# A change to a kernel

A Trainium2 kernel in raw Bass. Each change is traced through the code before it is run; then its result is given, and at the end why.

## The inputs

From the reference program:

~~~python
D_MODEL = 1024
BATCH = 1
SEQ = 512
DEPTH = 2
N_HEADS = 4
HEAD_DIM = D_MODEL // N_HEADS
BLOCK = 128
D_FF = 2816
N_EXPERTS = 8
TOP_K = 2
D_FF_EXPERT = D_FF // 4
PLE_DIM = 256
N_A = DEPTH // 2
N_B = DEPTH - N_A
N_DENSE = (DEPTH + 1) // 2
N_MOE = DEPTH // 2
DEEPNORM_ALPHA = (2.0 * DEPTH) ** 0.25
DEEPNORM_BETA = (8.0 * DEPTH) ** -0.25
FORGET_BIAS_INIT = 2.0
LN_EPS = 1e-5
kernel_name = "yoco_stickbreak_fox_moe_deepnorm"
_drawn_inputs = setup_inputs
def setup_inputs(seed: int = 0) -> dict:
    key = jax.random.key(seed)
    ks = jax.random.split(key, 20)
    d = D_MODEL
    f32 = jnp.float32
    sd = d ** -0.5
    beta = DEEPNORM_BETA
    nrm = lambda k, shape: jax.random.normal(k, shape, f32)
    x = nrm(ks[0], (BATCH, SEQ, d))
    p = nrm(ks[1], (DEPTH, BATCH, SEQ, PLE_DIM))
    qkv_col_scale = jnp.concatenate([jnp.ones((2 * d,), f32), jnp.full((d,), beta, f32)])
    a_w_qkv = nrm(ks[2], (N_A, d, 3 * d)) * sd * qkv_col_scale
    a_w_o = nrm(ks[3], (N_A, d, d)) * sd * beta
    kvf_col_scale = jnp.concatenate([jnp.ones((d,), f32), jnp.full((d,), beta, f32),
                                     jnp.ones((N_HEADS,), f32)])
    kvf_w = nrm(ks[4], (d, 2 * d + N_HEADS)) * sd * kvf_col_scale
    kvf_b_f = FORGET_BIAS_INIT + 0.1 * nrm(ks[5], (N_HEADS,))
    b_w_q = nrm(ks[6], (N_B, d, d)) * sd
    b_w_o = nrm(ks[7], (N_B, d, d)) * sd * beta
    ffn_w_gu = nrm(ks[8], (N_DENSE, d, 2 * D_FF)) * sd
    ffn_w_down = nrm(ks[9], (N_DENSE, D_FF, d)) * (D_FF ** -0.5) * beta
    moe_w_router = nrm(ks[10], (N_MOE, d, N_EXPERTS)) * sd
    moe_w_gu = nrm(ks[11], (N_MOE, N_EXPERTS, d, 2 * D_FF_EXPERT)) * sd
    moe_w_down = nrm(ks[12], (N_MOE, N_EXPERTS, D_FF_EXPERT, d)) * (D_FF_EXPERT ** -0.5) * beta
    ple_w_proj = nrm(ks[13], (DEPTH, PLE_DIM, d)) * (PLE_DIM ** -0.5) * beta
    ple_w_gate = nrm(ks[14], (DEPTH, d, d)) * sd
    ln_g = 1.0 + 0.02 * nrm(ks[15], (DEPTH, 2, d))
    ln_b = 0.02 * nrm(ks[16], (DEPTH, 2, d))
    return {"x": x, "p": p, "a_w_qkv": a_w_qkv, "a_w_o": a_w_o,
            "kvf_w": kvf_w, "kvf_b_f": kvf_b_f, "b_w_q": b_w_q, "b_w_o": b_w_o,
            "ffn_w_gu": ffn_w_gu, "ffn_w_down": ffn_w_down,
            "moe_w_router": moe_w_router, "moe_w_gu": moe_w_gu, "moe_w_down": moe_w_down,
            "ple_w_proj": ple_w_proj, "ple_w_gate": ple_w_gate,
            "ln_g": ln_g, "ln_b": ln_b}
def setup_inputs(seed=0):
    import zlib
    import numpy as np
    out = dict(_drawn_inputs(seed))
    spreads = {}
    factors = {'kvf_b_f': 64.0}
    for name, (base, spread) in spreads.items():
        noise = np.random.default_rng([zlib.crc32(name.encode()), seed]).standard_normal(out[name].shape)
        drawn = base * np.exp(spread * noise) if base else spread * noise
        out[name] = jnp.asarray(drawn.astype(out[name].dtype))
    for name, factor in factors.items():
        out[name] = (out[name] * factor).astype(out[name].dtype)
    return out
~~~

## The kernel

This version passes the check below. Parts that the changes do not touch are left out, as marked.

~~~python
from contextlib import ExitStack
import concourse.bass as bass
from concourse import mybir
F32 = mybir.dt.float32
R32 = mybir.dt.float32r
U32 = mybir.dt.uint32
I32 = mybir.dt.int32
ACT = mybir.ActivationFunctionType
ALU = mybir.AluOpType
AX = mybir.AxisListType
P = 128
SEQ = 512
D = 1024
KD = D // P
TT = SEQ // P
# ... lines 16 to 19 left out
KF = FF // P
NE = 8
FE = 704
FW = 512
FR = FE - FW
KE = -(-FE // P)
FE_LAST = FE - (KE - 1) * P
PD = 256
KP = PD // P
# ... lines 29 to 34 left out
RAW = 4
SPLIT = 2
DEEP = 4
CH = 1536
WID = [SEQ - n * P for n in range(TT)]
OFF = [sum(WID[:n]) for n in range(TT)]
TRI = sum(WID)
PHASES = [
# ... lines 43 to 49 stand in the diff
for _n, (_name, _count, _size) in enumerate(PHASES):
    BASE[_name], SIZE[_name], COUNT[_name] = _at, _size, _count
    NEXT_SIZE[_name] = PHASES[_n + 1][2] if _n + 1 < len(PHASES) else 0
    _at += _count
CHUNKS = _at
assert all(b % RAW == 0 for b in BASE.values())
# ... lines 56 to 69 left out
    return nc.Fori(0, NE, engines=[eng.engine], hint_back_edge=True, head_slot={eng.engine: 0})
L0 = BASE["moe"]
SLOTS = 6
def slot_loads(e, c):
    return (L0 // RAW if c % SLOTS < RAW else 0) + 12 // SLOTS * e + c // SLOTS + 1
# ... lines 75 to 85 stand in the diff
def hidden_tiles(half):
    return slice(0, FW // P) if half == 0 else slice(FW // P, KE)
def out_bank(half, t, n):
    return half * (2 if n <= 2 else 4) + t
def share(t, n):
    return 1 if t < n - 1 else TT - n + 1
DRAINED, _n = {}, 0
for _name in ("q0", "k0", "v0", "o0", "gu", "down", "proj0", "gate0", "q1", "k1", "v1", "o1", "proj1", "turn", "gate1"):
    DRAINED[_name] = _n
    _n += 0 if _name in ("proj0", "proj1", "v0", "v1") else COUNT.get(_name, KD)
OUT_HI, _n = {}, 0
for _name in ("q0", "k0", "gu", "q1", "k1"):
    OUT_HI[_name] = _n
    _n += COUNT[_name]
EARLY = ("q0", "o0", "gu", "gate0", "q1", "o1")
# ... lines 101 to 125 left out
def build(nc, x, p, a_w_qkv, a_w_o, kvf_w, kvf_b_f, b_w_q, b_w_o, ffn_w_gu, ffn_w_down,
          moe_w_router, moe_w_gu, moe_w_down, ple_w_proj, ple_w_gate, ln_g, ln_b, out):
    with ExitStack() as ctx:
# ... lines 129 to 139 left out
        def sem(name):
            return ctx.enter_context(nc.semaphore(name))
        x_exact = sb("x_exact", [P, KD, SEQ])
        work0 = place[0]
        x_hi = sb("x_hi", [P, KD, SEQ], R32)
# ... lines 145 to 148 left out
        ring = raw + [at(f"ring{i}", [P, CH], F32, base + 6 * i * 1024) for i in range(SLOTS - RAW)]
# ... lines 150 to 198 left out
        G = (place[0] + 63) // 64 * 64
        KB = 1024
# ... lines 201 to 217 left out
        he = at("he", [P, TT, KE * P], F32, G + 16 * KB)
# ... lines 219 to 269 left out
        WB = [(m + 1) * P for m in range(TT)]
        OB = [sum(WB[:m]) for m in range(TT)]
        bank = [ctx.enter_context(nc.psum_tensor(f"bank{i}", [P, 512], F32)) for i in range(8)]
        x_dram = nc.dram_tensor("x_dram", (SEQ, D), F32, kind="Internal").ap()
        y_dram = nc.dram_tensor("y_dram", (2 * SEQ + P, D), F32, kind="Internal").ap()
        raw_loaded = [sem(f"raw_loaded{i}") for i in range(SLOTS)]
# ... lines 276 to 283 left out
        chunk_done = sem("chunk_done")
# ... lines 285 to 358 left out
        list_step = sem("list_step")
        list_ready = sem("list_ready")
        indexed = sem("indexed")
        padded = sem("padded")
        packed_moved = sem("packed_moved")
# ... lines 364 to 370 stand in the diff
        xg_hi_ready = sem("xg_hi_ready")
        xg_ready = sem("xg_ready")
        silu_ready = sem("silu_ready")
        he_ready = sem("he_ready")
        he_turned = sem("he_turned")
        het_hi_ready = sem("het_hi_ready")
        het_ready = sem("het_ready")
# ... lines 378 to 405 left out
        def flat(slot, k, n):
            return ring[slot][:, 0:k * n].rearrange("p (k n) -> p k n", k=k)
# ... lines 408 to 411 left out
        def _(sp_eng):
            def slot_free(q, j):
                sp_eng.wait_ge(lo_ready, 4 * q + j - RAW + 1)
            def from_cols(w, col0, k=KD, n=P):
                def step(q, i, j, last):
                    if not isinstance(q, int) or q > 0:
                        slot_free(q, j)
                    sp_eng.dma_start(flat(j, k, n), cols(w, col0 + (RAW * i + j) * n, n)).then_inc(raw_loaded[j], 16)
# ... lines 420 to 429 left out
            def v_step(w, col0):
                wv = w.rearrange("(g k p) n -> g p k n", p=P, g=2)
                def step(q, i, j, last):
                    slot_free(q, j)
                    sp_eng.dma_start(flat(j, 4, 256), wv[j % 2][:, :, bass.ds(col0 + (2 * i + j // 2) * 256, 256)]
                                     ).then_inc(raw_loaded[j], 16)
                return step
            def gu_step(q, i, j, last):
                slot_free(q, j)
                sp_eng.dma_start(flat(j, KD, P), cols(ffn_w_gu[0], (2 * i + j // 2) * P + (j % 2) * FF)
                                 ).then_inc(raw_loaded[j], 16)
            def down_step(q, i, j, last):
                wd = ffn_w_down[0].rearrange("(g k p) n -> g p k n", p=P, g=2)
                slot_free(q, j)
                sp_eng.dma_start(flat(j, KF // 2, P), wd[j % 2][:, :, bass.ds((2 * i + j // 2) * P, P)]
                                 ).then_inc(raw_loaded[j], 16)
# ... lines 446 to 467 left out
            quads(sp_eng, "proj0", from_cols(ple_w_proj[0], 4 * P, KP, P))
# ... lines 469 to 474 left out
            quads(sp_eng, "proj1", from_cols(ple_w_proj[1], 0, KP, 256))
            q0 = BASE["moe"] // RAW
            def raw_free(e, c):
                if c < RAW:
                    sp_eng.wait_ge(lo_ready, L0 - RAW + c + 1)
                elif c < SLOTS:
                    sp_eng.wait_ge(rows_copied, TT)
# ... lines 482 to 503 stand in the diff
                    src = moe_w_down[0][bass.ds(e, 1), r0:r0 + full * P, col:col + 512]
                    s = (8 + c) % SLOTS
                    sp_eng.dma_start(flat(s, 3, 512)[:, 0:full, :], src.rearrange("e (k p) n -> p (e k) n", p=P)
                                     ).then_inc(raw_loaded[s], 16)
                    if c >= 2:
                        src = moe_w_down[0][bass.ds(e, 1), (KE - 1) * P:FE, col:col + 512]
                        sp_eng.dma_start(ring[s][0:FE_LAST, 1024:1536], src.rearrange("e p n -> (e p) n")
                                         ).then_inc(last_loaded[c - 2], 16)
            def load_gate(c):
                if c < SLOTS:
                    raw_free(NE, c)
                else:
                    sp_eng.wait_ge(lo_ready, low_count(NE, c - RAW))
                s = c if c < SLOTS else c - RAW
                rows = ple_w_gate[1][2 * P * (c % RAW):2 * P * (c % RAW + 1), c // RAW * 512:(c // RAW + 1) * 512]
                sp_eng.dma_start(flat(s, 2, 512), rows.rearrange("(k p) n -> p k n", p=P)).then_inc(raw_loaded[s], 16)
# ... lines 520 to 544 left out
        def _(pool):
# ... lines 546 to 557 left out
            for t, op, fill, mult, step in cuts:
                pool.affine_select(out=t[:, :], in_=t[:, :], pattern=[[step, P]], compare_op=op, fill=fill,
                                   base=0, channel_multiplier=mult).then_inc(built, 1)
# ... lines 561 to 577 left out
            def gather_rows(rows, count_e):
                def body(n):
                    for t in range(n):
# ... lines 581 to 583 left out
                        ).then_inc(xg_loaded, 16 * share(t, n))
                by_tiles(pool, count_e, body)
            def gather(e, indexed_to):
                pool.tensor_copy(gather_i[:, :], token_i[:, bass.ds(TT * e, TT)]).then_inc(indexed, 1)
                pool.wait_ge(indexed, indexed_to)
                gather_rows(gather_i, pool.value_load(tiles_i[0:1, bass.ds(e, 1)], min_val=1, max_val=TT))
            def store_rows(e, indexed_to):
                def add_halves(n):
                    if n == 2:
                        y = y_tok[1][0:HALF, :].rearrange("p (k n) -> p k n", n=2 * P)
                        pool.tensor_tensor(y, y, y_rest, ALU.add).then_inc(y_added, 1)
                    else:
                        pool.nop().then_inc(y_added, 1)
                def store(n):
                    for t in range(n):
                        r = HALF if packed(t, n) else P
                        pool.indirect_dma_start(y_dram, bass.IndirectOffsetOnAxis(ap=store_i[0:r, t:t + 1], axis=0),
                                                y_tok[t][0:r, :], None).then_inc(y_stored, 16 * share(t, n))
# ... lines 602 to 624 left out
        def _(pe):
# ... lines 626 to 633 left out
            def expert_weights(e, c):
                pe.wait_ge(lo_ready, low_count(e, c))
# ... lines 636 to 679 left out
            def value_chunk(l, c):
# ... lines 681 to 683 left out
                for t in range(TT):
                    for k in range(4):
                        w, kk = slice(k * 256, (k + 1) * 256), c % 2 * 4 + k
# ... lines 687 to 753 left out
            tiles("q0", x_hi, x_lo, arriving=0, between={3: turn_ln})
            tiles("k0", x_hi, x_lo, ahead=1)
# ... lines 756 to 811 left out
            def down_step(q, i, j, last):
# ... lines 813 to 815 left out
                for k in range(KF // 2):
                    w, kk = slice(k * P, (k + 1) * P), j % 2 * (KF // 2) + k
# ... lines 818 to 938 left out
            def turn_first(e):
                pe.wait_ge(xg_loaded, 16 * TT * e + 16 * TT)
                turn_tile(0).then_inc(first_turned, 1)
            def turn_x(e, count_e):
                def body(n):
                    pe.wait_ge(first_turned, e + 1)
                    pe.nop().then_inc(xg_turned, share(0, n))
                    for t in range(1, n):
                        if t >= 2:
                            pe.wait_ge(xg_ready, TT * e + t - 1)
                        turn_tile(t).then_inc(xg_turned, share(t, n))
                by_tiles(pe, count_e, body)
            q0 = BASE["moe"] // RAW
# ... lines 952 to 971 stand in the diff
                    kk = c // 2 * 3 + k
                    o, m_hi, m_lo = bank[out_bank(c % 2, t, n)][:, :], w_hi[c][:, k * 512:(k + 1) * 512], w_lo[c][:, k * 512:(k + 1) * 512]
                    if packed(t, n):
                        mm = packed_mm(o, het_hi[:, kk, P:2 * P], m_hi, m_lo, kk == 0, kk == KE - 1)
                    else:
                        mm = mm3(o, het_hi[:, kk, t * P:(t + 1) * P], het_lo[:, kk, t * P:(t + 1) * P], m_hi, m_lo,
                                 kk == 0, kk == KE - 1)
                return mm
            def turn_hidden(e, half, n):
# ... lines 981 to 1023 stand in the diff
                        if c == 1:
                            pe.wait_ge(xg_ready, TT * e + 2 * TT)
                        for t in range(n):
                            mm = second_half(t, c, n)
                        mm.then_inc(chunk_done, 1)
                by_tiles(pe, here, body)
            pe.wait_ge(list_ready, 1)
            def turn_all(n):
                for t in range(n):
# ... lines 1033 to 1037 left out
                    if t == 0:
                        mm.then_inc(first_turned, 1)
                        pe.wait_ge(first_turned, 1)
                        pe.nop().then_inc(xg_turned, share(0, n))
                    else:
                        mm.then_inc(xg_turned, share(t, n))
# ... lines 1044 to 1076 left out
        def _(act):
            def split_hi(q, j, n, last64=None):
                act.wait_ge(raw_loaded[j], 16 * (q + 1))
                if not isinstance(q, int) or 4 * q + j >= SPLIT:
                    act.wait_ge(chunk_done, 4 * q + j - 1)
                if last64 is None:
                    act.copy(w_hi[j % 2][:, 0:n], raw[j][:, 0:n]).then_inc(hi_ready, 1)
                else:
                    act.wait_ge(last_loaded[j // 2], last64)
                    act.copy(w_hi[j % 2][:, 0:1024], raw[j][:, 0:1024])
                    act.copy(w_hi[j % 2][0:FE_LAST, 1024:1536], raw[j][0:FE_LAST, 1024:1536]).then_inc(hi_ready, 1)
# ... lines 1088 to 1093 left out
            def deep_ahead(q, i, j):
                if 4 * i + j + DEEP - 1 < COUNT["gate1"]:
                    c = 4 * q + j + DEEP - 1
                    act.wait_ge(raw_loaded[c % RAW], 16 * (c // RAW + 1))
                    act.wait_ge(chunk_done, c + 1 - DEEP)
                    act.copy(w_hi[c % DEEP][:, 0:SIZE["gate1"]], raw[c % RAW][:, 0:SIZE["gate1"]]).then_inc(hi_ready, 1)
            def tiles_hi(name, dst, scale=1.0, between={}):
                def step(q, i, j, last):
                    ahead(name, q, j, last)
                    act.wait_ge(chunk_done, 4 * q + j + 1)
# ... lines 1104 to 1110 left out
            def value_hi(l, g):
                for b in range(2):
                    if b:
                        act.wait_ge(chunk_done, BASE[VALUES[l]] + 2 * g + 2)
# ... lines 1115 to 1118 left out
            def embed_hi(name, j):
                s, c = embed_place(name, j)
                act.wait_ge(raw_loaded[j], 16 * (BASE[name] // RAW + 1))
# ... lines 1122 to 1221 left out
            tiles_hi("q0", q_hi, SCALE)
            tiles_hi("k0", k_hi)
# ... lines 1224 to 1259 left out
            def gu_step(q, i, j, last):
# ... lines 1261 to 1268 left out
                act.wait_ge(chunk_done, 4 * q + j + 1)
                act.activation(h_tmp[j // 2][:, :], bank[j - 1][:, :], ACT.Silu).then_inc(gated, 1)
                act.wait_ge(hidden, m + 1)
                act.copy(h_hi[:, m, :], h_tmp[j // 2][:, :]).then_inc(out_hi, 2)
# ... lines 1273 to 1290 left out
            def turned_b(h, m):
                act.wait_ge(w_turned, TT * h + m + 1)
                src = bank[m][:, 0:WB[m]].rearrange("p (n t) -> p n t", t=P)
                act.copy(wt[:, 0:m + 1, DT * h, m * P:(m + 1) * P], src).then_inc(wt_hi_ready, 1)
# ... lines 1295 to 1311 left out
            def rows_out(j):
                act.wait_ge(chunk_done, BASE["proj1"] + j + 1)
# ... lines 1314 to 1319 left out
            for t in range(TT):
                act.wait_ge(rows_turned, t + 1)
                act.copy(x_rows[:, t, 0:512], bank[ROW_BANKS[t]][:, :])
                act.copy(x_rows[:, t, 512:1024], bank[ROW_BANKS[t] + 1][:, :]).then_inc(rows_copied, 1)
# ... lines 1324 to 1334 left out
            q0 = BASE["moe"] // RAW
# ... lines 1336 to 1338 left out
            def x_high(e, count_e):
                def body(n):
                    for t in range(n):
# ... lines 1342 to 1345 left out
                        w = HALF if packed(t, n) else P
                        for b in range(2):
                            op = act.copy(x_hi[:, 4 * b:4 * b + 4, t * P:t * P + w],
                                          bank[6 - t % 2 * 2 + b][:, :].rearrange("p (k t) -> p k t", t=P)[:, :, 0:w])
                        op.then_inc(xg_hi_ready, share(t, n))
                by_tiles(act, count_e, body)
            def deep_hi(e, c):
                e, c = (e, c) if c < 12 else (e + 1, c - 12)
                j, s = c % DEEP, ring[c % SLOTS]
                act.wait_ge(raw_loaded[c % SLOTS], 16 * slot_loads(e, c))
# ... lines 1356 to 1403 stand in the diff
                    for c in range(2, 4):
                        deep_hi(e, 8 + c + DEEP - 1)
                        act.wait_ge(chunk_done, 4 * q0 + 12 * e + 8 + c + 1)
                        if c == 2:
                            act.wait_ge(y_free, e + 1)
                        for t in range(n):
                            f, b = slice(c % 2 * 512, (c % 2 + 1) * 512), bank[out_bank(c % 2, t, n)]
                            if packed(t, n):
                                act.copy(y_tok[1][0:HALF, f], b[0:HALF, :])
                                act.copy(y_rest[:, c % 2 * 2:c % 2 * 2 + 2, :], b[HALF:P, :].rearrange("p (k n) -> p k n", n=2 * P)
                                         ).then_inc(banks_out, share(t, n))
                            else:
                                act.copy(y_tok[t][:, f], b[:, :]).then_inc(banks_out, share(t, n))
                    if n > 2:
                        act.wait_ge(y_free, e + 2)
                        act.copy(settled[:, :], eps[:, :])
                by_tiles(act, count_e, body)
            act.wait_ge(rows_stored, 16 * TT)
            act.wait_ge(chunk_done, 4 * q0)
            deep_hi(0, 1)
            act.activation(x_back[0][:, :], x_rows[:, 0, :], ACT.Copy, scale=ALPHA).then_inc(x_scaled, 1)
            x_high(0, count(0))
# ... lines 1426 to 1437 stand in the diff
                act.wait_ge(raw_loaded[s], 16 * ((L0 // RAW if s < RAW else 0) + 12 // SLOTS * NE + (1 if c < SLOTS else 2)))
                if c == RAW - 1:
                    act.wait_ge(chunk_done, BASE["gate1"])
                else:
                    act.wait_ge(xg_ready, TT * NE + TT)
                act.copy(gate_hi[c][:, 0:n], ring[s][:, 0:n]).then_inc(hi_ready, 1)
# ... lines 1444 to 1487 left out
        def _(dve):
            def minus(dst, a, b):
                return dve.tensor_tensor(dst, a, b, ALU.subtract)
            def split_lo(q, j, n, last64=False):
                dve.wait_ge(hi_ready, 4 * q + j + 1)
                if last64:
                    minus(w_lo[j % 2][:, 0:1024], raw[j][:, 0:1024], w_hi[j % 2][:, 0:1024].bitcast(F32))
                    minus(w_lo[j % 2][0:FE_LAST, 1024:1536], raw[j][0:FE_LAST, 1024:1536],
                          w_hi[j % 2][0:FE_LAST, 1024:1536].bitcast(F32)).then_inc(lo_ready, 1)
# ... lines 1497 to 1654 left out
            tiles_lo("q0", q_hi, q_lo, SCALE, between={3: copy_ln})
            mask(floor_a)
            tiles_lo("k0", k_hi, k_lo)
# ... lines 1658 to 1758 left out
            def turned_b(h, m):
                dve.wait_ge(wt_hi_ready, TT * h + m + 1)
                src = bank[m][:, 0:WB[m]].rearrange("p (n t) -> p n t", t=P)
# ... lines 1762 to 1805 left out
            dve.tensor_tensor(sel_any[:, 0:TT, :], sel[:, 0, :, :], sel[:, 1, :, :], ALU.add).then_inc(route_step, 1)
# ... lines 1807 to 1813 left out
            dve.tensor_scalar(tiles_f[0][:, 0:NE], counts, float(P), 1.0, ALU.is_gt, ALU.add).then_inc(slot_step, 1)
# ... lines 1815 to 1817 left out
            dve.scalar_tensor_tensor(out=tiles_f[1][:, 0:NE], in0=counts, scalar=1.5 * P, in1=tiles_f[0][:, 0:NE],
                                     op0=ALU.is_gt, op1=ALU.add).then_inc(slot_step, 1)
# ... lines 1820 to 1822 left out
            dve.scalar_tensor_tensor(out=tiles_f[0][:, 0:NE], in0=counts, scalar=3.0 * P, in1=tiles_f[1][:, 0:NE],
                                     op0=ALU.is_gt, op1=ALU.add).then_inc(slot_step, 1)
# ... lines 1825 to 1835 left out
            dve.scalar_tensor_tensor(out=place_d[:, :, :], in0=place_f[:, :, :], scalar=-2.0 * SEQ, in1=part_f[0][:, :, :],
                                     op0=ALU.add, op1=ALU.subtract).then_inc(split_step, 1)
# ... lines 1838 to 1845 left out
            def read_list():
                dve.wait_ge(list_done, 1)
                dve.tensor_scalar(place_c[:, :], bank[6][:, 0:SLOT_TILES], spare[:, 0:1], None, ALU.add).then_inc(list_step, 1)
# ... lines 1849 to 1854 left out
                dve.tensor_tensor(past[0][:, :], past[0][:, :], past[1][:, :], ALU.add).then_inc(list_step, 1)
                dve.wait_ge(list_step, 3)
                dve.tensor_tensor(token_i[:, :], past[0][:, :], place_c[:, :], ALU.add).then_inc(list_ready, 1)
            read_list()
            ahead("proj1", q_proj, 2, False)
            dve.wait_ge(gate_exp, 1)
            dve.tensor_scalar(g_sum[:, :], g_exp[:, :], 1.0, None, ALU.add).then_inc(gate_step, 1)
            dve.wait_ge(gate_step, 1)
            dve.reciprocal(g_one[:, :], g_sum[:, :]).then_inc(gate_step, 1)
            dve.wait_ge(gate_step, 2)
            dve.tensor_tensor(g_two[:, :], g_exp[:, :], g_one[:, :], ALU.mult).then_inc(gate_step, 1)
            ahead("proj1", q_proj, 3, True)
            q0 = BASE["moe"] // RAW
            for t in range(TT):
# ... lines 1869 to 1875 stand in the diff
                def body(n):
                    for t in range(n):
                        dve.wait_ge(xg_hi_ready, TT * e + t + 1)
                        for b in range(2):
                            k, s = slice(4 * b, 4 * b + 4), slice(t * P, (t + 1) * P)
                            src = bank[6 - t % 2 * 2 + b][:, :].rearrange("p (k t) -> p k t", t=P)
                            if packed(t, n):
                                op = low(x_hi[:, k, P + HALF:2 * P], src[:, :, 0:HALF], x_hi[:, k, P:P + HALF])
                            else:
                                op = low(x_lo[:, k, s], src, x_hi[:, k, s])
                        op.then_inc(xg_ready, share(t, n))
                by_tiles(dve, count_e, body)
            def deep_lo(e, c):
                e, c = (e, c) if c < 12 else (e + 1, c - 12)
                j, s = c % DEEP, ring[c % SLOTS]
                dve.wait_ge(hi_ready, L0 + 12 * e + c + 1)
                n = chunk_size(c)
                minus(w_lo[j][:, 0:n], s[:, 0:n], w_hi[j][:, 0:n].bitcast(F32)).then_inc(lo_ready, 1)
            def turned_lo_parts(e, half, n):
# ... lines 1895 to 1901 stand in the diff
                        op = low(het_hi[:, k, P + HALF:2 * P], src[:, :, 0:HALF], het_hi[:, k, P:P + HALF])
                    else:
                        op = low(het_lo[:, k, s], src, het_hi[:, k, s])
# ... lines 1905 to 1946 stand in the diff
            deep_lo(0, 2)
            with experts(nc, dve) as e:
# ... lines 1949 to 1955 stand in the diff
                dve.wait_ge(hi_ready, BASE["gate1"] + c + 1)
                if c >= RAW:
                    dve.wait_ge(lo_ready, low_count(NE, c - RAW))
                minus(gate_lo[c][:, 0:n], ring[c if c < SLOTS else c - RAW][:, 0:n], gate_hi[c][:, 0:n].bitcast(F32)).then_inc(lo_ready, 1)
            def combine(t):
                dve.wait_ge(y_first_loaded[t], 16)
                dve.wait_ge(x_scaled, t + 1)
                dve.scalar_tensor_tensor(out=y_one[:, t, :], in0=y_one[:, t, :], scalar=g_one[:, t:t + 1],
                                         in1=x_back[t][:, :], op0=ALU.mult, op1=ALU.add).then_inc(first_added, 1)
                dve.wait_ge(first_added, t + 1)
                dve.wait_ge(y_loaded[t], 16)
                dve.scalar_tensor_tensor(out=y_two[:, t, :], in0=y_two[:, t, :], scalar=g_two[:, t:t + 1],
                                         in1=y_one[:, t, :], op0=ALU.mult, op1=ALU.add, accum_out=row_stats[:, 0, t:t + 1]
# ... lines 1969 to 1972 left out
            def gain(t):
                dve.wait_ge(centre_ready, t + 1)
                dve.scalar_tensor_tensor(out=y_one[:, t, :], in0=y_two[:, t, :], scalar=row_stats[:, 1, t:t + 1],
                                         in1=g_row[:, :], op0=ALU.add, op1=ALU.mult).then_inc(gained, 1)
            def finish_norm(t):
# ... lines 1978 to 1981 left out
                for h in range(2):
                    f = slice(h * 512, (h + 1) * 512)
                    dve.scalar_tensor_tensor(out=y_two[:, t, f], in0=y_one[:, t, f], scalar=row_stats[:, 4, t:t + 1],
                                             in1=b_row[:, f], op0=ALU.mult, op1=ALU.add).then_inc(x3_ready, 1)
# ... lines 1986 to 1990 left out
            def output(t):
                for h in range(2):
                    f = slice(h * 512, (h + 1) * 512)
                    dve.wait_ge(sig_ready, 2 * t + h + 1)
                    dve.tensor_tensor(y_one[:, t, f], x_back[t][:, f], proj_tok[:, t, f], ALU.mult).then_inc(gate_scaled, 1)
                    dve.wait_ge(gate_scaled, 2 * t + h + 1)
                    dve.tensor_tensor(y_one[:, t, f], y_one[:, t, f], y_two[:, t, f], ALU.add).then_inc(out_ready, 1)
# ... lines 1998 to 2038 left out
~~~

## The check

Each version is built for the chip and then run in the instruction-level simulator with its race detector on. The run must end, and the outputs must be finite and agree with the reference within bounds. A version can fail by a data race, a semaphore race, a deadlock, NaN or inf, wrong values, a read of memory that it has not written, or a refusal by the build. The simulator fills memory that was never written with NaN and refuses most reads of bytes that still belong to an earlier tile.

## Change 1, to the kernel above

~~~diff
--- before.py
+++ after.py
@@ -43,7 +43,7 @@
     ("q0", 8, KD * P), ("k0", 8, KD * P), ("v0", 8, 4 * 256), ("o0", 8, KD * P),
     ("ple0", 4, KP * P), ("gu", 2 * KF, KD * P), ("down", 16, KF // 2 * P), ("proj0", 4, KP * P), ("gate0", 8, KD * P),
     ("q1", 8, KD * P), ("k1", 8, KD * P), ("v1", 8, 4 * 256), ("o1", 8, KD * P),
-    ("proj1", 4, KP * 256), ("moe", NE * 12, CH), ("gate1", 8, KD * P),
+    ("proj1", 4, KP * 256), ("moe", NE * 12, 2 * FE), ("gate1", 8, KD * P),
 ]
 BASE, SIZE, COUNT, NEXT_SIZE = {}, {}, {}, {}
 _at = 0
@@ -75,11 +75,13 @@
 def low_count(e, c):
     return L0 + 12 * e + c + 1
 def chunk_size(c):
-    return (1536, 1536, 1024, 1536, 1536, 1024)[c] if c < 6 else 1536
+    return 2 * FE if c < 8 else 1536
+def up_bank(t, n):
+    return 4 + t if n <= 2 else t
 def rest_bank(t, n):
-    return 2 + t if n <= 2 else t
-def hidden_bank(half, t, n):
-    return 6 + t if half == 0 and n <= 2 else 4 + t
+    return 2 + t if n <= 2 else 4 + t
+def hidden_bank(half, t):
+    return 4 * half + t
 HALF = P // 2
 def packed(t, n):
     return n == 2 and t == 1
@@ -364,7 +366,7 @@
         packed_sum = sem("packed_sum")
         y_added = sem("y_added")
         y_summed = sem("y_summed")
-        rest_loaded = [sem(f"rest_loaded{i}") for i in range(2)]
+        up_done = sem("up_done")
         xg_loaded = sem("xg_loaded")
         first_turned = sem("first_turned")
         xg_turned = sem("xg_turned")
@@ -482,22 +484,14 @@
                 e, c = (e, c - SLOTS) if c >= SLOTS else (e - 1, c + 12 - SLOTS)
                 sp_eng.wait_ge(lo_ready, low_count(e, c))
             with experts(nc, sp_eng) as e:
-                for c in range(6):
-                    k0, nk, col = c % 3 * 3, (3, 3, 2)[c % 3], c // 3 * FE
+                for c in range(8):
+                    k0, col = c % 4 * 2, c // 4 * FE
                     if c == 3:
                         sp_eng.wait_ge(xg_loaded, 16 * TT)
-                    src = moe_w_gu[0][bass.ds(e, 1), k0 * P:(k0 + nk) * P, col:col + FW]
+                    src = moe_w_gu[0][bass.ds(e, 1), k0 * P:(k0 + 2) * P, col:col + FE]
                     raw_free(e, c)
-                    sp_eng.dma_start(flat(c, nk, FW), src.rearrange("e (k p) n -> p (e k) n", p=P)
-                                     ).then_inc(raw_loaded[c], 16)
-                for c in (6, 7):
-                    s, raw_at = c % SLOTS, flat(c % SLOTS, 4, 2 * FR)
-                    src = moe_w_gu[0][bass.ds(e, 1), (c - 6) * 4 * P:(c - 5) * 4 * P, :]
-                    raw_free(e, c)
-                    sp_eng.dma_start(raw_at[:, :, 0:FR], src[:, :, FW:FE].rearrange("e (k p) n -> p (e k) n", p=P)
-                                     ).then_inc(raw_loaded[s], 16)
-                    sp_eng.dma_start(raw_at[:, :, FR:2 * FR], src[:, :, FE + FW:2 * FE].rearrange("e (k p) n -> p (e k) n", p=P)
-                                     ).then_inc(rest_loaded[s], 16)
+                    sp_eng.dma_start(flat(c % SLOTS, 2, FE), src.rearrange("e (k p) n -> p (e k) n", p=P)
+                                     ).then_inc(raw_loaded[c % SLOTS], 16)
                 for c in range(4):
                     full, r0, col = (3, 2)[c // 2], c // 2 * 3 * P, c % 2 * 512
                     raw_free(e, 8 + c)
@@ -952,20 +946,24 @@
             def packed_mm(o, s_both, m_hi, m_lo, start, stop):
                 pe.matmul(o, s_both, m_hi, start=start, stop=False, skip_group_check=True)
                 return pe.matmul(o, s_both, m_lo, start=False, stop=stop, skip_group_check=True)
-            def x_columns(o, t, n, kk, c, w):
+            def x_columns(o, t, n, kk, c, w, start):
                 m_hi, m_lo = w_hi[c % DEEP][:, w], w_lo[c % DEEP][:, w]
                 if packed(t, n):
-                    return packed_mm(o, x_hi[:, kk, P:2 * P], m_hi, m_lo, kk == 0, kk == KD - 1)
+                    return packed_mm(o, x_hi[:, kk, P:2 * P], m_hi, m_lo, start, kk == KD - 1)
                 return mm3(o, x_hi[:, kk, t * P:(t + 1) * P], x_lo[:, kk, t * P:(t + 1) * P], m_hi, m_lo,
-                           kk == 0, kk == KD - 1)
-            def wide_columns(t, c, n):
-                for k in range((3, 3, 2)[c % 3]):
-                    mm = x_columns(bank[c // 3 * 4 + t][:, :], t, n, c % 3 * 3 + k, c, slice(k * FW, (k + 1) * FW))
+                           start, kk == KD - 1)
+            def wide_columns(c, n):
+                for t in range(n):
+                    for k in range(2):
+                        kk, b = c % 4 * 2 + k, t if c < 4 else up_bank(t, n)
+                        mm = x_columns(bank[b][:, :], t, n, kk, c, slice(k * FE, k * FE + FW), kk == 0)
                 return mm
-            def rest_columns(t, c, n):
-                for k in range(4):
-                    mm = x_columns(bank[rest_bank(t, n)][:, 0:2 * FR], t, n, (c - 6) * 4 + k, c,
-                                   slice(k * 2 * FR, (k + 1) * 2 * FR))
+            def rest_columns(c, n):
+                for t in range(n):
+                    for k in range(2):
+                        kk, u = c % 4 * 2 + k, c // 4
+                        mm = x_columns(bank[rest_bank(t, n)][:, u * FR:(u + 1) * FR], t, n, kk, c,
+                                       slice(k * FE + FW, (k + 1) * FE), kk == 0 and u == 0)
                 return mm
             def second_half(t, c, n):
                 for k in range(3):
@@ -981,43 +979,46 @@
                 for t in range(n):
                     pe.wait_ge(he_ready, 8 * e + half * TT + t + 1)
                     for i, k in enumerate(range(KE)[hidden_tiles(half)]):
-                        mm = pe.transpose(bank[hidden_bank(half, t, n)][:, i * P:(i + 1) * P],
+                        mm = pe.transpose(bank[hidden_bank(half, t)][:, i * P:(i + 1) * P],
                                           he[:, t, k * P:(k + 1) * P], ident[:, :])
                     mm.then_inc(he_turned, share(t, n))
             def expert(e):
                 here, after = count(e), count(e + 1)
                 def body(n):
-                    for c in range(8):
+                    for c in range(6):
                         expert_weights(e, c)
                         if c == 0:
                             pe.wait_ge(xg_ready, TT * e + TT)
                             pe.wait_ge(banks_out, 8 * e + (4 if n <= 2 else 8))
-                        if c == 3:
+                        if c == 4 and n > 2:
+                            pe.wait_ge(silu_ready, 8 * e + 2 * TT)
+                        wide_columns(c, n)
+                        if c == 0:
                             pe.wait_ge(banks_out, 8 * e + 8)
-                        if c == 6 and n > 2:
-                            pe.wait_ge(silu_ready, 8 * e + TT)
-                        for t in range(n):
-                            mm = wide_columns(t, c, n) if c < 6 else rest_columns(t, c, n)
-                        mm.then_inc(chunk_done, 1)
-                        if c == 6:
-                            turn_hidden(e, 0, n)
+                        rest_columns(c, n).then_inc(chunk_done, 1)
+                    expert_weights(e, 6)
+                    wide_columns(6, n)
+                    expert_weights(e, 7)
+                    wide_columns(7, n).then_inc(up_done, 1)
+                    rest_columns(6, n).then_inc(chunk_done, 1)
+                    rest_columns(7, n).then_inc(chunk_done, 1)
+                    turn_hidden(e, 0, n)
+                    turn_hidden(e, 1, n)
+                    if n <= 2:
+                        turn_first(e + 1)
                     expert_weights(e, 8)
                     pe.wait_ge(het_ready, 8 * e + TT)
-                    if n > 2:
-                        pe.wait_ge(he_ready, 8 * e + 2 * TT)
                     for t in range(n):
                         mm = second_half(t, 0, n)
                     mm.then_inc(chunk_done, 1)
-                    turn_hidden(e, 1, n)
                     if n <= 2:
                         expert_weights(e, 9)
                         for t in range(n):
                             mm = second_half(t, 1, n)
                         mm.then_inc(chunk_done, 1)
+                    pe.wait_ge(het_ready, 8 * e + 2 * TT)
                     if n > 2:
-                        pe.wait_ge(het_ready, 8 * e + 2 * TT)
-                    turn_first(e + 1)
-                    pe.wait_ge(het_ready, 8 * e + 2 * TT)
+                        turn_first(e + 1)
                     turn_x(e + 1, after)
                     for c in range(2 if n <= 2 else 1, 4):
                         expert_weights(e, 8 + c)
@@ -1356,48 +1357,42 @@
                 act.wait_ge(chunk_done, L0 + 12 * e + c + 1 - DEEP)
                 if c in (10, 11):
                     act.wait_ge(last_loaded[c - 10], 16 * e + 16)
-                if c in (6, 7):
-                    act.wait_ge(rest_loaded[c - 6], 16 * e + 16)
                 n = chunk_size(c)
                 act.copy(w_hi[j][:, 0:n], s[:, 0:n]).then_inc(hi_ready, 1)
             def hidden_hi(e, half, n):
                 for t in range(n):
                     act.wait_ge(he_turned, 8 * e + half * TT + t + 1)
                     ks, w = hidden_tiles(half), HALF if packed(t, n) else P
-                    src = bank[hidden_bank(half, t, n)][:, 0:len(range(KE)[ks]) * P].rearrange("p (k t) -> p k t", t=P)
+                    src = bank[hidden_bank(half, t)][:, 0:len(range(KE)[ks]) * P].rearrange("p (k t) -> p k t", t=P)
                     act.copy(het_hi[:, ks, t * P:t * P + w], src[:, :, 0:w]).then_inc(het_hi_ready, share(t, n))
             def until_turned(e, count_e):
                 def body(n):
-                    for c in range(10):
+                    for c in range(7):
                         deep_hi(e, c + DEEP - 1)
-                        if c == 2:
-                            act.wait_ge(chunk_done, 4 * q0 + 12 * e + 3)
+                        if c == 3:
+                            act.wait_ge(chunk_done, 4 * q0 + 12 * e + 4)
                             if n == 2:
-                                act.copy(he[0:HALF, 2, 0:FW], bank[1][HALF:P, :]).then_inc(packed_moved, 1)
+                                act.copy(he[0:HALF, 2, 0:FW], bank[1][HALF:P, :])
+                                act.copy(he[0:HALF, 2, FW:FE], bank[3][HALF:P, 0:FR]).then_inc(packed_moved, 1)
                             else:
                                 act.nop().then_inc(packed_moved, 3)
-                            for t in range(n):
-                                if packed(t, n):
-                                    act.wait_ge(packed_sum, 3 * e + 1)
-                                    act.activation(he[0:HALF, 1, 0:FW], he[0:HALF, 1, 0:FW], ACT.Silu).then_inc(silu_ready, share(t, n))
-                                else:
-                                    act.activation(he[:, t, 0:FW], bank[t][:, :], ACT.Silu).then_inc(silu_ready, share(t, n))
-                        if c == 5 and n == 2:
-                            act.wait_ge(chunk_done, 4 * q0 + 12 * e + 6)
-                            act.copy(he[0:HALF, 3, 0:FW], bank[5][HALF:P, :]).then_inc(packed_moved, 1)
-                        if c == 7:
-                            act.wait_ge(chunk_done, 4 * q0 + 12 * e + 8)
-                            if n == 2:
-                                act.copy(he[0:HALF, 2, 0:2 * FR], bank[3][HALF:P, 0:2 * FR]).then_inc(packed_moved, 1)
-                            for t in range(n):
-                                if packed(t, n):
-                                    act.wait_ge(packed_sum, 3 * e + 3)
-                                    act.activation(he[0:HALF, 1, FW:FE], he[0:HALF, 2, 0:FR], ACT.Silu).then_inc(silu_ready, share(t, n))
-                                else:
-                                    act.activation(he[:, t, FW:FE], bank[rest_bank(t, n)][:, 0:FR], ACT.Silu
-                                                   ).then_inc(silu_ready, share(t, n))
-                        if c in (6, 8):
-                            hidden_hi(e, c // 8, n)
+                            for half, f in enumerate((slice(0, FW), slice(FW, FE))):
+                                for t in range(n):
+                                    if packed(t, n):
+                                        act.wait_ge(packed_sum, 3 * e + 1)
+                                        act.activation(he[0:HALF, 1, f], he[0:HALF, 1, f], ACT.Silu).then_inc(silu_ready, share(t, n))
+                                    elif half == 0:
+                                        act.activation(he[:, t, f], bank[t][:, :], ACT.Silu).then_inc(silu_ready, share(t, n))
+                                    else:
+                                        act.activation(he[:, t, f], bank[rest_bank(t, n)][:, 0:FR], ACT.Silu).then_inc(silu_ready, share(t, n))
+                    if n == 2:
+                        act.wait_ge(up_done, e + 1)
+                        act.copy(he[0:HALF, 3, 0:FW], bank[5][HALF:P, :]).then_inc(packed_moved, 1)
+                        act.wait_ge(chunk_done, 4 * q0 + 12 * e + 8)
+                        act.copy(he[0:HALF, 3, FW:FE], bank[3][HALF:P, FR:2 * FR]).then_inc(packed_moved, 1)
+                    hidden_hi(e, 0, n)
+                    hidden_hi(e, 1, n)
+                    deep_hi(e, 10)
                 by_tiles(act, count_e, body)
             def second_product(e, count_e):
                 def body(n):
@@ -1426,12 +1421,14 @@
             act.wait_ge(x_scaled, 1)
             deep_hi(0, 2)
             act.nop().then_inc(banks_out, 8)
-            act.wait_ge(padded, 1)
+            act.wait_ge(padded, 2)
             act.preload_act_table_set("silu_and_others")
             with experts(nc, act) as e:
                 here, after = count(e), count(e + 1)
                 until_turned(e, here)
                 x_high(e + 1, after)
+                deep_hi(e, 11)
+                deep_hi(e, 12)
                 second_product(e, here)
             def gate_high(c):
                 s, n = c if c < SLOTS else c - RAW, SIZE["gate1"]
@@ -1869,7 +1866,8 @@
                 dve.memset(he[:, t, FE:], 0.0)
             dve.memset(he[HALF:P, 1, 0:FE], 0.0)
             dve.wait_ge(rows_copied, TT)
-            dve.memset(ring[5][FE_LAST:, chunk_size(5):], 0.0).then_inc(padded, 1)
+            for s in (4, 5):
+                dve.memset(ring[s][FE_LAST:, 2 * FE:], 0.0).then_inc(padded, 1)
             def count(e):
                 return dve.value_load(tiles_i[0:1, bass.ds(e, 1)], min_val=1, max_val=TT)
             def x_low(e, count_e):
@@ -1895,7 +1893,7 @@
                 for t in range(n):
                     k, s = hidden_tiles(half), slice(t * P, (t + 1) * P)
                     dve.wait_ge(het_hi_ready, 8 * e + half * TT + t + 1)
-                    src = bank[hidden_bank(half, t, n)][:, 0:len(range(KE)[k]) * P].rearrange("p (k t) -> p k t", t=P)
+                    src = bank[hidden_bank(half, t)][:, 0:len(range(KE)[k]) * P].rearrange("p (k t) -> p k t", t=P)
                     if n > 2 and half == t == 0:
                         dve.wait_ge(y_free, e + 1)
                     if packed(t, n):
@@ -1905,42 +1903,35 @@
                     op.then_inc(het_ready, share(t, n))
             def until_turned(e, count_e):
                 def body(n):
-                    for c in range(9):
+                    for c in range(7):
                         deep_lo(e, c + DEEP - 1)
-                        if c == 2:
+                        if c == 3:
                             if n == 2:
                                 dve.wait_ge(packed_moved, 3 * e + 1)
-                                dve.tensor_tensor(he[0:HALF, 1, 0:FW], he[0:HALF, 2, 0:FW], bank[1][0:HALF, :], ALU.add
+                                dve.tensor_tensor(he[0:HALF, 1, 0:FW], he[0:HALF, 2, 0:FW], bank[1][0:HALF, :], ALU.add)
+                                dve.tensor_tensor(he[0:HALF, 1, FW:FE], he[0:HALF, 2, FW:FE], bank[3][0:HALF, 0:FR], ALU.add
                                                   ).then_inc(packed_sum, 1)
                             else:
                                 dve.nop().then_inc(packed_sum, 3)
-                        if c == 5:
-                            dve.wait_ge(chunk_done, 4 * q0 + 12 * e + 6)
-                            for t in range(n):
-                                if packed(t, n):
-                                    o, up = he[0:HALF, 1, 0:FW], he[0:HALF, 3, 0:FW]
-                                    dve.wait_ge(packed_moved, 3 * e + 2)
-                                    dve.tensor_tensor(up, up, bank[5][0:HALF, :], ALU.add).then_inc(packed_sum, 1)
-                                    dve.wait_ge(packed_sum, 3 * e + 2)
-                                else:
-                                    o, up = he[:, t, 0:FW], bank[4 + t][:, :]
-                                dve.wait_ge(silu_ready, 8 * e + t + 1)
-                                dve.tensor_tensor(o, o, up, ALU.mult).then_inc(he_ready, share(t, n))
-                        if c == 7:
+                    for half, f in enumerate((slice(0, FW), slice(FW, FE))):
+                        if half == 0:
+                            dve.wait_ge(up_done, e + 1)
+                        else:
                             dve.wait_ge(chunk_done, 4 * q0 + 12 * e + 8)
-                            if n == 2:
-                                both = he[0:HALF, 2, 0:2 * FR]
-                                dve.wait_ge(packed_moved, 3 * e + 3)
-                                dve.tensor_tensor(both, both, bank[3][0:HALF, 0:2 * FR], ALU.add).then_inc(packed_sum, 1)
-                            for t in range(n):
-                                if packed(t, n):
-                                    o, up = he[0:HALF, 1, FW:FE], he[0:HALF, 2, FR:2 * FR]
-                                else:
-                                    o, up = he[:, t, FW:FE], bank[rest_bank(t, n)][:, FR:2 * FR]
-                                dve.wait_ge(silu_ready, 8 * e + TT + t + 1)
-                                dve.tensor_tensor(o, o, up, ALU.mult).then_inc(he_ready, share(t, n))
-                        if c in (6, 8):
-                            turned_lo_parts(e, c // 8, n)
+                        for t in range(n):
+                            up = bank[up_bank(t, n)][:, :] if half == 0 else bank[rest_bank(t, n)][:, FR:2 * FR]
+                            o = he[:, t, f]
+                            if packed(t, n):
+                                o, moved = he[0:HALF, 1, f], he[0:HALF, 3, f]
+                                dve.wait_ge(packed_moved, 3 * e + 2 + half)
+                                dve.tensor_tensor(moved, moved, up[0:HALF, :], ALU.add).then_inc(packed_sum, 1)
+                                dve.wait_ge(packed_sum, 3 * e + 2 + half)
+                                up = moved
+                            dve.wait_ge(silu_ready, 8 * e + half * TT + t + 1)
+                            dve.tensor_tensor(o, o, up, ALU.mult).then_inc(he_ready, share(t, n))
+                    turned_lo_parts(e, 0, n)
+                    turned_lo_parts(e, 1, n)
+                    deep_lo(e, 10)
                 by_tiles(dve, count_e, body)
             deep_lo(0, 1)
             x_low(0, count(0))
@@ -1949,7 +1940,7 @@
                 here, after = count(e), count(e + 1)
                 until_turned(e, here)
                 x_low(e + 1, after)
-                for c in (12, 13, 14):
+                for c in (11, 12, 13, 14):
                     deep_lo(e, c)
             def gate_low(c):
                 n = SIZE["gate1"]
~~~

### Trace

1. The diff, hunk by hunk.
- PHASES: size of "moe" goes from CH = 1536 to 2*FE = 1408; touches SIZE["moe"] and NEXT_SIZE["proj1"].
- Helpers: chunk_size is 1408 for c < 8; new up_bank; rest_bank for n > 2 is 4+t; hidden_bank is 4*half+t.
- Semaphores: rest_loaded removed, up_done added.
- SP: eight gate/up chunks of [2, 704], slot c % 6, raw_loaded.
- PE helpers: start is passed in; rest_columns puts gate in columns 0:192 and up in 192:384 of one bank.
- PE expert body: reordered, touching chunk_done, up_done, silu_ready, banks_out, het_ready, banks 0 to 7.
- ACT: rest_loaded wait removed; moves and Silu at c == 3; deep_hi 11 and 12 moved behind x_high; padded wait 2.
- DVE: memset of ring[4] and ring[5]; multiplies after the loop; deep_lo 11 moved behind x_low.

2. Slots and counts. Chunks 0..11 use slots 0..5, 0..5, one raw_loaded increment each, so slot_loads still matches: two loads per slot per expert. ACT issues deep_hi 3..9, 10, 11, 12, then 13 and 14 in second_product; DVE issues deep_lo 3..9, 10, 11..14. That is 12 each. chunk_done gets 6+2+4 = 12. packed_moved and packed_sum total 3, silu_ready and he_ready 8, for n = 2 and otherwise. flat(s, 2, 704) is 1408 columns, inside 1536. The counts agree.

3. Unwritten ring bytes. Chunks 10 and 11 land in slots 4 and 5 and write 0:1024 on all partitions and 1024:1536 on partitions 0:64; deep_hi copies 0:1536. Chunks 4 and 5 wrote 0:1408 earlier. The hole is [64:, 1408:1536], exactly `ring[s][FE_LAST:, 2 * FE:]`, zeroed for both slots. `act.wait_ge(padded, 2)` covers both memsets. Chunks 8 and 9 fill all 1536 columns. No hole remains.

4. Two groups in one bank. For n = 2, t = 0, rest bank is 2. Chunk 0, k = 0 has start true on 0:192. Chunks 4..7 write 192:384 with start false. The Trainium skill, "PSUM — Partial Sum Buffer", states that a first matmul clears the written bits of the whole bank, and that a later group on disjoint columns then overwrites at its first matmul. No other start hits that bank in between for n <= 2. For n > 2 wide up columns go to bank t and rest to 4+t, also separate. The up half accumulates correctly.

5. Reads of the rest bank while PE writes it. ACT, after chunk_done 4*q0+12e+4, reads `bank[rest_bank(t, n)][:, 0:FR]` and, for n = 2, `bank[3][HALF:P, 0:FR]`; DVE reads `bank[3][0:HALF, 0:FR]`. PE goes on to `rest_columns(4, n)`, writing columns 192:384 of the same banks on all 128 partitions. Is that write held back?
- For n > 2: `pe.wait_ge(silu_ready, 8 * e + 2 * TT)` stands before chunk 4, and silu_ready reaches 8e+8 only after all Silu reads. Closed.
- For n <= 2 that wait is skipped. The only wait before chunk 4 is `pe.wait_ge(lo_ready, low_count(e, 4))`. deep_lo(e, 4) is issued at loop c = 1, behind deep_hi(e, 4), which needs chunk_done L0+12e+1. Both precede the c == 3 block.
- Chunks 5 and 6 are deep_hi at c = 2 and c = 3, also before the Silu block.
- Chunk 7 is deep_hi at c = 4, after the block, so rest_columns(6) and (7) are behind it through `expert_weights(e, 7)`.
So rest_columns(4) and rest_columns(5) write banks 2 and 3 with nothing ordering them against ACT's reads.

6. Does that case occur, and is it a fault? 512 tokens with top 2 over 8 experts average 128 rows. tiles is 1 + (count>128) + (count>192) + (count>384), so n is 1 or 2 for counts up to 192, and expert 0 very likely takes the branch. For e = 0, n = 1: PE finishes chunk 3, ACT passes chunk_done L0+4 and reads bank 2, columns 0:192. PE meanwhile runs wide_columns(4) into bank 4 and then rest_columns(4) into bank 2, columns 192:384. The same skill page states that a TensorE write and a ScalarE read on one bank and quadrant collide even at disjoint columns, and that guarding must be by bank. Before the change the rest Silu waited for chunk_done +8, with PE finished in that bank. The bytes are disjoint, but the conflict of banks is real and new.

7. ACT against DVE on bank 3, n = 2. DVE reads partitions 0:64 of banks 1 and 3 after packed_moved 3e+1. ACT's Silu read of PSUM at that time is bank 0; its read of bank 2 comes behind `packed_sum` 3e+1. Later ACT copies `bank[5][HALF:P, :]` and DVE reads bank 5 behind packed_moved 3e+2. These are ordered. DVE's read of bank 3, columns 0:192, shares the exposure of step 5.

8. Same-engine neighbours. Two ACT copies carry one packed_moved increment on the second, and two DVE adds carry one packed_sum increment; they write disjoint columns and each runs on one FIFO queue. `moved` is read behind `dve.wait_ge(packed_sum, 3 * e + 2 + half)`. he[.., 3, ..] is written by ACT after up_done; expert e-1's reads of it ended before its he_ready. No read-after-write is left open.

9. Transpose banks. Half 0 uses bank t: for n <= 2 banks 0 and 1 were last read by Silu, covered through he_ready. For n > 2 bank t holds up columns, read by the multiply that raises he_ready 8e+t+1. Half 1 uses 4+t, behind he_ready 8e+5+t, which follows both reads of that bank. turn_first for n <= 2 writes banks 6 and 7 by x_high's indexing; turn_tile's body is left out. second_half(t, 0) writes bank t behind het_ready 8e+4; second_half(t, 1) writes 2+t, and turn_hidden(e, 1) has waited for the last readers. For n > 2 `xg_ready` guards c == 1. These close.

10. Deadlock. wide_columns(7) needs deep_hi(e, 7), needing chunk_done +4, met. deep_hi(8) and (9) need +5 and +6, raised before chunk 6. deep_hi(e, 10) needs +7. x_high(e+1) precedes deep_hi(11); PE reaches turn_first and turn_x needing only chunks 8 and 9, split earlier. w_hi slot 2 (chunk 6) is reused by chunk 10 behind +7, raised by rest_columns(6). No cycle appears. How `ahead` uses NEXT_SIZE["proj1"] is left out; 1408 fits chunk 0.

11. Weighing. Counts, padding, accumulation flags and the wait graph hold. One fault remains: for n <= 2, PE's chunks 4 and 5 write banks 2 and 3 unordered with ACT's and DVE's reads of the gate half. The missing order exists on every schedule from the first such expert. The uncertainty is whether disjoint columns of one bank are reported. The forecast is a PSUM bank conflict reported as a data race.

Verdict before the run: it fails with a data race (chance of passing: 36 in 100).

### Result

The version failed with a data race.

~~~text
PsumBankConflict: PSUM bank conflict (core 0): Activation READ(bank2) and the earlier PE WRITE(bank2) both use PSUM bank 2, partitions 0-31, and nothing orders them: the earlier instruction is PE instruction #4641 and engine Activation is only synchronized with PE instructions through #4622.
Prior Instruction I-4969 :  PE Matmult out=[dt.float32@bank2_set+192:[[512, 128], [1, 192]]] in=[dt.float32r@w_hi1_57_set+512:[[1536, 128], [1, 192]], dt.float32r@x_hi_50_set+1024:[[4096, 128], [1, 128]]] start_tensor_calc=False stop_tensor_calc=False tile_size=(128, 128) tile_position=(0, 0) 
Current Instruction I-7547 : ACT Activation out=[dt.float32@he_131_set+512:[[3072, 128], [1, 192]]] in=[dt.float32@bank2_set:[[512, 128], [1, 192]], 0, 1, 0] func=ActivationFunctionType.Silu  update:S[silu_ready]+=4
~~~

## Trying a fix

Step 5 of the trace names this fault. The prior instruction, PE `I-2969`'s counterpart in the message, is I-4969 (PE #4641), writing `bank2` from column 192. The current one, I-7547, is the Silu of the gate half, raising `silu_ready` by 4, so n is 1; Activation knows PE only through #4622. A repair must order `rest_columns(4, n)` behind `silu_ready`.

~~~diff
--- before.py
+++ after.py
@@ -994,4 +994,6 @@
                             pe.wait_ge(silu_ready, 8 * e + 2 * TT)
                         wide_columns(c, n)
+                        if c == 4 and n <= 2:
+                            pe.wait_ge(silu_ready, 8 * e + 2 * TT)
                         if c == 0:
                             pe.wait_ge(banks_out, 8 * e + 8)
~~~

The wait holds columns 192:384 of banks 2 and 3 until every Silu has run; for n of 2 the packed Silu follows `packed_sum`, so DVE's reads are covered too. `silu_ready` reaches 8e + 8 for every n. ACT gets there with `chunk_done` at 4, which PE has already raised, so no cycle forms. Wide columns of chunk 4 use banks 4 and 5 and stay unheld. A later fault in left-out lines remains the main risk. Chance of passing: 73 in 100.

The patched version passed the check.

The run passed; the patched version was not run on a chip. The wait cures the fault, and chunk 5, queued behind it, is held too. It gives up the overlap of `rest_columns(4, n)`, chunk 5 and the wide columns of chunk 6 with the Silu block; what follows was already behind that block through `expert_weights(e, 7)`. "`I-2969`'s counterpart" is false: the message names I-4969, and its `w_hi1` and `x_hi` +1024 make it chunk 5. "A repair must order" is too strong: a separate bank for the up rest would also do.

## Why change 1 failed

The rule comes from the Trainium skill, "PSUM — Partial Sum Buffer": a TensorE write and a ScalarE read on one bank and quadrant collide even at disjoint columns. Before the change the rest Silu waited for `chunk_done` +8, when PE had finished in that bank.

A chip would raise `PSUM_COLLISION` and could read wrong data when the accesses overlap (not run).

The trace in hindsight. The forecast was right. Step 5 found the skipped `silu_ready` wait, and step 6 applied the bank rule to bank 2 with n = 1, the case reported. Step 6 walked chunk 4; the message's write belongs to chunk 5, which step 5 also listed. One detail of step 9 was false: for n = 2 bank 1 is last read by ACT's copy and DVE's add, since the packed tile's Silu reads `he`; its cover through `he_ready` still holds. Step 8's statement that the reads of `he[.., 3, ..]` for expert e-1 ended before its `he_ready` is false when that expert has four tiles: PE's transposes read that tile after `he_ready`. PE raises `up_done` for expert e behind those transposes, so ACT's write is still ordered. The result settles step 11's doubt: disjoint columns of one bank are reported. The bank 3 reads for n = 2 (steps 5 and 7) were not run to a report; the patched version orders them too, because the packed Silu raises `silu_ready` only after `packed_sum`. Step 6 guessed the expert's count; steps 9 and 10 rested on the left-out `turn_tile` and `ahead`.

To carry over. When two matmul groups share a PSUM bank and the first is read before the second ends, check in every branch of the tile count that some chain of waits, direct or through other engines, orders those reads and PE's later writes to the same bank and quadrant. Disjoint columns do not separate the accesses.
